# A change to a kernel

A Trainium2 kernel in Tile. Each change is traced through the code before it is run; then its result is given, and at the end why.

## The inputs

From the reference program:

~~~python
D_MODEL = 2048
BATCH = 1
SEQ = 256
DEPTH = 2
N_META = 16
D_MIX = 2 * D_MODEL
EPS = 1e-6
POOL_WIDTH = D_MIX // 4
POOL_WINDOWS = (2, 4, 8, 16)
POOL_GROUP = POOL_WIDTH // 4
SSD_WIDTH = D_MIX // 2
SSD_HEADDIM = 64
SSD_HEADS = SSD_WIDTH // SSD_HEADDIM
SSD_GROUPS = 4
SSD_STATE = 128
SSD_CONV = 4
SSD_CHUNK = 128
SSD_CONV_DIM = SSD_WIDTH + 2 * SSD_GROUPS * SSD_STATE
ATTN_WIDTH = D_MIX // 4
ATTN_HEADDIM = 128
ATTN_HEADS = ATTN_WIDTH // ATTN_HEADDIM
ATTN_KV_HEADS = 2
IDX_HEADS = 16
IDX_HEADDIM = 64
INDEX_TOPK = 256
Q_BLOCK = 128
ROPE_THETA = 500000.0
ROPE_FRACTION = 4
SPLIT_SIZES = (POOL_WIDTH, POOL_WIDTH,
               SSD_WIDTH, SSD_CONV_DIM, SSD_HEADS,
               ATTN_HEADS * ATTN_HEADDIM,
               ATTN_KV_HEADS * ATTN_HEADDIM,
               ATTN_KV_HEADS * ATTN_HEADDIM,
               ATTN_WIDTH,
               IDX_HEADS * IDX_HEADDIM, IDX_HEADDIM, IDX_HEADS)
D_IN = sum(SPLIT_SIZES)
_drawn_inputs = setup_inputs
def setup_inputs(seed: int = 0) -> dict:
    key = jax.random.key(seed)
    ks = jax.random.split(key, 14)
    f = jnp.float32
    x = jax.random.normal(ks[0], (BATCH, SEQ, D_MODEL), f)
    meta_tokens = jax.random.normal(ks[1], (N_META, D_MODEL), f)
    pre_norm_w = 1.0 + 0.1 * jax.random.normal(ks[2], (DEPTH, D_MODEL), f)
    post_norm_w = 1.0 + 0.1 * jax.random.normal(ks[3], (DEPTH, D_MODEL), f)
    w_in = jax.random.normal(ks[4], (DEPTH, D_MODEL, D_IN), f) * D_MODEL ** -0.5
    pool_w = jax.random.normal(ks[5], (DEPTH, len(POOL_WINDOWS), POOL_GROUP, POOL_GROUP), f) * POOL_GROUP ** -0.5
    pool_scale = 1.0 + 0.1 * jax.random.normal(ks[6], (DEPTH, POOL_WIDTH), f)
    conv_w = jax.random.normal(ks[7], (DEPTH, SSD_CONV, SSD_CONV_DIM), f) * SSD_CONV ** -0.5
    conv_b = 0.01 * jax.random.normal(ks[8], (DEPTH, SSD_CONV_DIM), f)
    dt0 = jnp.exp(jax.random.uniform(ks[9], (DEPTH, SSD_HEADS), f)
                  * (math.log(0.1) - math.log(0.001)) + math.log(0.001))
    dt_bias = dt0 + jnp.log(-jnp.expm1(-dt0))
    a_log = jnp.log(jax.random.uniform(ks[10], (DEPTH, SSD_HEADS), f, minval=1.0, maxval=16.0))
    d_skip = 1.0 + 0.1 * jax.random.normal(ks[11], (DEPTH, SSD_HEADS), f)
    ssd_norm_w = 1.0 + 0.1 * jax.random.normal(ks[12], (DEPTH, SSD_WIDTH), f)
    w_out = jax.random.normal(ks[13], (DEPTH, D_MIX, D_MODEL), f) * D_MIX ** -0.5
    return {'x': x, 'meta_tokens': meta_tokens, 'pre_norm_w': pre_norm_w, 'post_norm_w': post_norm_w,
            'w_in': w_in, 'pool_w': pool_w, 'pool_scale': pool_scale, 'conv_w': conv_w, 'conv_b': conv_b,
            'dt_bias': dt_bias, 'a_log': a_log, 'd_skip': d_skip, 'ssd_norm_w': ssd_norm_w, 'w_out': w_out}
def setup_inputs(seed=0):
    import zlib
    import numpy as np
    out = dict(_drawn_inputs(seed))
    spreads = {}
    factors = {'conv_b': 4.119}
    for name, (base, spread) in spreads.items():
        noise = np.random.default_rng([zlib.crc32(name.encode()), seed]).standard_normal(out[name].shape)
        drawn = base * np.exp(spread * noise) if base else spread * noise
        out[name] = __import__('jax').numpy.asarray(drawn.astype(out[name].dtype))
    for name, factor in factors.items():
        out[name] = (out[name] * factor).astype(out[name].dtype)
    return out
~~~

## The kernel

This version passes the check below. Parts that the changes do not touch are left out, as marked.

~~~python
import math
from contextlib import ExitStack
import numpy as np
import concourse.bass as bass
import concourse.tile as tile
from concourse import mybir
from concourse._compat import with_exitstack
F32 = mybir.dt.float32
F32R = mybir.dt.float32r
AF = mybir.ActivationFunctionType
OP = mybir.AluOpType
AX = mybir.AxisListType
PSUM = bass.MemoryType.PSUM
DRAM = bass.MemoryType.DRAM
P = 128
T = 272
NM = 16
DM = 2048
EPS = 1e-6
NEG = -1.0e30
# ... lines 21 to 27 stand in the diff
               "dt": 7168, "q": 7200, "k": 8224, "v": 8480, "ag": 8736, "iq": 9760,
               "ik": 10784, "iw": 10848}
        self.off = off
        b = []
        def add(kind, i, s0, s1=None):
            s1 = s0 + P if s1 is None else s1
            b.append((kind, i, (s0, s1)))
# ... lines 35 to 47 left out
        for i in range(4):
            add("pv", i, off["pv"] + 256 * i)
            add("pg", i, off["pg"] + 256 * i)
        self.blocks = b
        cols = []
        for _, _, ss in b:
            for s in ss:
                cols.append(np.arange(s, s + P))
        self.cols = np.concatenate(cols)
PLAN = Plan()
QSIDE = ("iq", "q", "ag", "z", "pg")
RAWB, HIB = 5, 6
UPDG = (3, 5, 7)
# ... lines 61 to 66 stand in the diff
KF = 0.375 * K1
@with_exitstack
def hybrid(ctx: ExitStack, tc: tile.TileContext, I, out, dbg=None, layers=2):
    nc = tc.nc
    dbg = dbg or {}
    const = ctx.enter_context(tc.tile_pool(name="const", bufs=1))
    slots = ctx.enter_context(tc.tile_pool(name="slots", bufs=1))
    wraw = ctx.enter_context(tc.tile_pool(name="wraw", bufs=RAWB))
    wsp = ctx.enter_context(tc.tile_pool(name="wsp", bufs=HIB))
    pr = ctx.enter_context(tc.tile_pool(name="pr", bufs=9))
    wk = ctx.enter_context(tc.tile_pool(name="wk", bufs=1))
    sm = ctx.enter_context(tc.tile_pool(name="sm", bufs=2))
    psg = ctx.enter_context(tc.tile_pool(name="psg", bufs=2, space=PSUM))
    psa = ctx.enter_context(tc.tile_pool(name="psa", bufs=4, space=PSUM))
    dram = ctx.enter_context(tc.tile_pool(name="dram", bufs=1, space=DRAM))
    ctx.enter_context(tc.manual_schedule())
    V, A, G, TE = nc.vector, nc.scalar, nc.gpsimd, nc.tensor
    def pair(name):
# ... lines 85 to 90 stand in the diff
    def bc(ap, shape):
        return ap.to_broadcast(shape)
    gens = []
    def spawn(g, delay=0):
        gens.append([delay, g])
    def tick():
        for e in list(gens):
            if e[0] > 0:
                e[0] -= 1
                continue
            try:
                e[0] = (next(e[1]) or 1) - 1
            except StopIteration:
                gens.remove(e)
    blocks = PLAN.blocks
    nblk = len(blocks)
    NLEAD = 2
    seq = []
    for l in range(layers):
        for q in range(4):
            seq.append(("m", l, 0, q))
# ... lines 112 to 121 stand in the diff
    his, los = {}, {}
    def load(upto):
# ... lines 124 to 132 stand in the diff
    def split(j):
        while hpos[0] < min(j, len(hseq)):
            i = hpos[0]
            w, h = hseq[i]
            load(w + RAWB)
            r = raws[w]
            hi = wsp.tile([P, 2, r.shape[2]], F32R, name=f"wh{i}", tag="wh", bufs=HIB)
            A.copy(hi, r[:, 2 * h:2 * h + 2])
            his[i] = hi
            hpos[0] += 1
        while opos[0] < min(j - 1, len(hseq)):
            i = opos[0]
            w, h = hseq[i]
            r = raws[w]
# ... lines 147 to 153 stand in the diff
        split(cur[0] + HIB)
        hi, lo = his.pop(cur[0]), los.pop(cur[0])
        cur[0] += 1
        for c, o in enumerate(outs):
            o = o[:, c0:T]
            for k2 in range(2):
                k = 2 * half + k2
                w_h, w_l = hi[:, k2, c * P:(c + 1) * P], lo[:, k2, c * P:(c + 1) * P]
                TE.matmul(o, w_h, u[:, 0, k, c0:T], start=first and k == 0, stop=False)
                TE.matmul(o, w_h, u[:, 1, k, c0:T], start=False, stop=False)
                TE.matmul(o, w_l, u[:, 0, k, c0:T], start=False, stop=last and k == 3)
# ... lines 165 to 167 left out
    def gemm_t(outs, m, first, last):
        for half in range(2):
            split(cur[0] + HIB)
            hi, lo = his.pop(cur[0]), los.pop(cur[0])
# ... lines 172 to 216 left out
    for i in range(2):
        t = const.tile([P, 2, 16 + T], F32, name=f"xpad{i}")
        G.memset(t[:, :, 0:16], 0.0)
        xpad.append(t)
    ikh = const.tile([P, 2, T], F32R, name="ikh")
# ... lines 222 to 229 stand in the diff
    def next_xpad():
        xpi[0] ^= 1
        return xpad[xpi[0]]
    h1d = dram.tile([4, P, 4, T], F32, name="h1d", tag="h1d")
    SHQ = [i ^ 16 for i in range(32)]
    SHI = [(i ^ 8) if i < 16 else i for i in range(32)]
    NB = (16, P, P)
    TB = ((0, 16), (16, 144), (144, 272))
    def layer(L, hs):
        t0 = 0 if L == 0 else NM
        last = L == layers - 1
        TQ = T - t0
        pa = par[:, L]
        if L == 0:
            SU, SA, SS, SP_ = (0, 1, 2, 3), (4, 5), (6, 7, 8, 9), (10, 11)
        else:
            SU, SA, SS, SP_ = (4, 5, 6, 7), (8, 9), (0, 1, 2, 3), (10, 11)
        SO, SR = (SU[0], SU[1]), (SU[2], SU[3])
        done = set()
        def until(key):
            while key not in done:
                yield 1
# ... lines 252 to 255 left out
        def make_u(i, k0, k1):
            h, u = hsl(i), us[i]
            for k in range(k0, k1):
                pw = pa[:, PRE + 4 * i + k:PRE + 4 * i + k + 1]
# ... lines 260 to 269 left out
        def g_r():
# ... lines 271 to 281 left out
            TE.matmul(ps[:, :T], ones, acc[:, 0], start=True, stop=True)
            v = acc[:, 0]
            V.tensor_scalar(v, ps[:, :T], 1.0 / DM, EPS, op0=OP.mult, op1=OP.add)
            rsqrt(G, r, v, acc[:, 1])
            dump(f"r{L}", r)
            for i in (2, 3):
                G.tensor_tensor(rope[:, i], rope[:, i], r, op=OP.mult)
            done.add("r")
            yield 4
            for i in (0, 1):
                G.tensor_tensor(rope[:, i], rope[:, i], r, op=OP.mult)
        r = wk.tile([P, T], F32, name=f"r{L}", tag="r")
        rope = wk.tile([P, 4, T], F32, name=f"rope{L}", tag="rope")
        scm = wk.tile([P, 1088], F32, name="scm", tag="yg")
# ... lines 296 to 309 stand in the diff
            t = pair("ropet")
            for i, p_ in enumerate(ps if isinstance(ps, list) else [ps[:, :nch]]):
                p_ = p_[:, None, :] if isinstance(ps, list) else p_
                m = p_.shape[1]
                V.stream_shuffle(t[:, i:i + m, c0:T], p_[:, :, c0:T], SHI if idx else SHQ)
                V.tensor_tensor(dst[:, i:i + m, c0:T], p_[:, :, c0:T], bc(rope[:, b:b + 1, c0:T], [P, m, n]), op=OP.mult)
            G.tensor_tensor(t[:, :nch, c0:T], t[:, :nch, c0:T], bc(rope[:, b + 1:b + 2, c0:T], [P, nch, n]), op=OP.mult)
            G.tensor_tensor(dst[:, :nch, c0:T], dst[:, :nch, c0:T], t[:, :nch, c0:T], op=OP.add)
# ... lines 318 to 320 left out
        def evac_r(dst, ps, nch, c0):
            V.tensor_tensor(dst, ps[:, :nch, c0:T], bc(r[:, None, c0:T], [P, nch, T - c0]), op=OP.mult)
        iw = wk.tile([P, 2, 16], F32, name="iw", tag="iw")
        dt = wk.tile([P, 3, 32], F32, name="dt", tag="dt")
        cs = wk.tile([P, 3, 32], F32, name="cs", tag="cs")
        wd = wk.tile([P, 2, 32], F32, name="wd", tag="wd")
        dec = wk.tile([P, 32], F32, name="dec", tag="dec")
        csd = dram.tile([32, T], F32, name=f"csd{L}", tag=f"csd{L}")
        def post_misc(ps):
            yield from until("r")
# ... lines 331 to 346 stand in the diff
            yield 1
            A.copy(ikh[0:64, 0], ikp[0:64, 1])
# ... lines 349 to 356 stand in the diff
            def st(name):
                return sm.tile([P, 3, 32], F32, name=name, tag=name, bufs=1)
            h_ = [wk.tile([P, n], F32, name="dtw", tag=tag) for n, tag in ((256, "bt"), (T, "cbm"))]
            n_, w_, z_, z2 = (t[:, o:o + 96].rearrange("p (b h) -> p b h", b=3) for t in h_ for o in (0, 96))
            x_, p_ = st("sx"), st("sp")
            ae = sm.tile([P, 1, 32], F32, name="ae", tag="ae", bufs=1)
            V.tensor_tensor(x_, dx[:, :, 0:32], bc(dtc[:, L, 0:1], [P, 3, 32]), op=OP.add)
            V.scalar_tensor_tensor(n_, x_, -1.0, x_, op0=OP.mult, op1=OP.min)
            A.activation(w_, n_, AF.Exp)
            A.activation(ae[:, 0], dtc[:, L, 1], AF.Exp)
# ... lines 367 to 373 left out
                V.scalar_tensor_tensor(p_, p_, 1.0 / c, z2, op0=OP.add, op1=OP.mult)
            yield 1
            for c in (9, 7, 5, 3):
                V.scalar_tensor_tensor(p_, p_, 1.0 / c, z2, op0=OP.add, op1=OP.mult)
            V.scalar_tensor_tensor(p_, p_, 1.0, z_, op0=OP.add, op1=OP.mult)
            V.tensor_scalar(n_, x_, 0.0, None, op0=OP.max)
            V.scalar_tensor_tensor(dt, p_, 2.0, n_, op0=OP.mult, op1=OP.add)
            da = st("sda")
            V.scalar_tensor_tensor(da, dt, -1.0, bc(ae, [P, 3, 32]), op0=OP.mult, op1=OP.mult)
# ... lines 383 to 391 stand in the diff
            pct = aux("pct")
            for b, (s0, s1) in enumerate(TB):
# ... lines 394 to 411 stand in the diff
        mixS, mixP = [None] * 4, []
        def mix_out(mix, f, c0, n):
            m, c = mix
            A.copy(m[:, 0, c:c + n, c0:T], f)
            V.tensor_tensor(m[:, 1, c:c + n, c0:T], f, m[:, 0, c:c + n, c0:T].bitcast(F32), op=OP.subtract)
        def post_iq(i, ps):
            yield from until("r")
            qr = pair("iqr")
            rope_v(qr, ps, 2, t0, True)
            done.add(("ev", "iq", i))
            yield 2
            qh = pr.tile([P, 2, T], F32R, name="iqh", tag="pair")
# ... lines 424 to 434 left out
            for c in range(3):
                if c < 2:
# ... lines 437 to 441 left out
                    s1 = pair("s1")[:, :, 0:144]
# ... lines 443 to 449 left out
                if pend is not None:
                    h0, p1, p2 = pend
                    for j in range(2):
                        for b, s in ((0, p1), (1, p2)):
                            _, _, m0, m1 = SEG[b]
# ... lines 455 to 465 left out
            if i == 3:
# ... lines 467 to 477 left out
                done.add("mb")
        def post_k(i, ps):
            rope_v(kT, ps, 2, 0, False)
            done.add(("ev", "k", i))
            yield 2
            done.add("k")
        def post_v(i, ps):
# ... lines 485 to 503 stand in the diff
            pl = aux("pl")
            TE.matmul(pl[:, 0:144], qr[:, c, 16:144], kT[:, kv, 0:144], start=True, stop=True)
            TE.matmul(pl[:, 144:416], qr[:, c, 144:272], kT[:, kv], start=True, stop=True)
            segs = [(0, 144, P), (144, 416, P)]
            if t0 == 0:
                TE.matmul(pl[0:16, 416:432], qr[:, c, 0:16], kT[:, kv, 0:16], start=True, stop=True)
                segs.append((416, 432, 16))
            SC = 128.0 ** -0.5
            V.scalar_tensor_tensor(lg[:, 0:416], pl[:, 0:416], SC, mb[:, 0:416], op0=OP.mult, op1=OP.add)
            if t0 == 0:
                V.scalar_tensor_tensor(lg[0:16, 416:432], pl[0:16, 416:432], SC, mb[0:16, 416:432],
                                       op0=OP.mult, op1=OP.add)
            nm = [sm.tile([P, 1], F32, name="nm", tag=f"nm{j}") for j in range(len(segs))]
            su = [sm.tile([P, 1], F32, name="su", tag=f"su{j}") for j in range(len(segs))]
            for j, (a0, a1, n) in enumerate(segs):
                V.tensor_reduce(nm[j][0:n], lg[0:n, a0:a1], op=OP.max, axis=AX.X, negate=True)
            yield 1
            for j, (a0, a1, n) in enumerate(segs):
                A.activation(lg[0:n, a0:a1], lg[0:n, a0:a1], AF.Exp, bias=nm[j][0:n], accum_out=su[j][0:n])
# ... lines 523 to 559 stand in the diff
            done.add(("ev", "q", i))
            ot = pair("ot")
            att[i] = ot
            yield 2
            for s in ("k", "v", "mb"):
                yield from until(s)
            h0, h1 = head(i, 0, qr, ot), head(i, 1, qr, ot)
            spawn(h0)
            spawn(h1, 2)
        def gate(ps, c0, key):
            g_ = pair("gate")
            evac_r(g_[:, :, c0:T], ps, 2, c0)
            done.add(("ev",) + key)
            yield 1
            A.activation(g_[:, :, c0:T], g_[:, :, c0:T], AF.Silu)
            yield 1
            return g_
# ... lines 577 to 584 stand in the diff
            dump_m(f"mixA{L}_{i}", g_)
            mix_out((mixA[i // 2], 2 * (i % 2)), g_[:, :, t0:T], t0, 2)
            done.add(f"mixA{i}")
        sd = {}
        def conv(x, dst, ch):
            for c in range(2):
                w = pa[:, CW + 4 * ch[c]:CW + 4 * ch[c] + 4]
                A.activation(dst[:, c], x[:, c, 13:13 + T], AF.Identity, scale=w[:, 0:1],
                             bias=pa[:, CB + ch[c]:CB + ch[c] + 1])
            yield 1
            for c in range(2):
                w = pa[:, CW + 4 * ch[c]:CW + 4 * ch[c] + 4]
# ... lines 597 to 601 left out
        def post_xs(i, ps):
# ... lines 603 to 605 left out
            done.add(("ev", "xs", i))
            yield 1
            if j == 0:
                if g:
                    yield from until(f"y{g - 1}")
                yield from until("cs")
                if g == 0:
                    for a_ in range(4):
# ... lines 614 to 621 stand in the diff
                s["yg"] = wk.tile([P, 4, T], F32, name="yg", tag="yg")
            else:
                while len(sd[g]["x"]) < 1:
                    yield 1
            s = sd[g]
# ... lines 627 to 667 stand in the diff
                sl = slice(16 + b * P, 144 + b * P)
# ... lines 669 to 681 stand in the diff
            H = wk.tile([P, 2, 8, 64], F32, name="H", tag="H")
# ... lines 683 to 691 stand in the diff
            M = slots.tile([P, 8, T], F32, name="M", tag=f"S{SP_[1]}")
            s["M"] = M
            for c in range(4):
                spawn(decay(g, c, M, csb, cbm, cT), c)
            yield 1
            V.tensor_tensor(H[:, 1].rearrange("p h d -> p (h d)"), H[:, 1].rearrange("p h d -> p (h d)"), p1, op=OP.add)
        def decay(g, c, M, csb, cbm, cT):
            hh = slice(2 * c, 2 * c + 2)
            for h in range(2 * c, 2 * c + 2):
                hg = 8 * g + h
                for b in range(2):
                    sl = slice(16 + b * P, 144 + b * P)
# ... lines 704 to 720 left out
        def ssd_y(g, c):
            s = sd[g]
            M, H, csb, xdt = s["M"], s["H"], s["csb"], s["xdt"]
            py = aux("py")
            if t0 == 0:
                for j in range(2):
                    h = 2 * c + j
                    TE.matmul(py[64 * j:64 * j + 64, 0:16], xdt[0:16, 0, h], M[0:16, h, 0:16], start=True, stop=True)
            for b in range(2):
                sl = slice(16 + b * P, 144 + b * P)
                for j in range(2):
                    h = 2 * c + j
                    TE.matmul(py[64 * j:64 * j + 64, sl], xdt[:, 1 + b, h], M[:, h, sl], start=True, stop=False)
                for j in range(2):
                    h = 2 * c + j
                    TE.matmul(py[64 * j:64 * j + 64, sl], H[:, b, h], csb[:, h, sl], start=False, stop=True)
            V.scalar_tensor_tensor(s["yg"][:, c, t0:], s["x"][c // 2][:, c % 2, t0:],
                                   pa[:, DSK + 4 * g + c:DSK + 4 * g + c + 1], py[:, t0:T], op0=OP.mult, op1=OP.add)
# ... lines 739 to 746 stand in the diff
                yield from until(f"M{g}_{c}")
                yield 1
                ssd_y(g, c)
# ... lines 750 to 752 left out
            q = pair("ysq")
            A.activation(q[:, :, t0:], ysl, AF.Square)
            G.tensor_tensor(q[:, 0, t0:], q[:, 0, t0:], q[:, 1, t0:], op=OP.add)
            if j == 0:
                s["q"] = q
                done.add(f"q{g}")
# ... lines 759 to 769 left out
            rsqrt(G, rg, v, q[:, 1, t0:])
            yield 3
            for c in range(4):
                V.scalar_tensor_tensor(yg[:, c, t0:], yg[:, c, t0:], pa[:, NW + 4 * g + c:NW + 4 * g + c + 1], rg,
                                       op0=OP.mult, op1=OP.mult)
            dump_m(f"mixS{L}_{g}", yg)
            m = slots.tile([P, 2, 4, T], F32R, name=f"mixS{L}_{g}", tag=f"S{SS[g]}")
            mixS[g] = m
# ... lines 778 to 787 stand in the diff
            done.add(("ev", "pv", i))
            if i == 0:
# ... lines 790 to 796 stand in the diff
                G.tensor_tensor(nx[:, :, lo:], src[:, :, lo:], src[:, :, lo - d:16 + T - d], op=OP.add)
# ... lines 798 to 812 stand in the diff
            if i == 0:
                for s in SP_:
                    mixP.append(slots.tile([P, 2, 4, T], F32R, name=f"mixP{L}_{s}", tag=f"S{s}"))
            while i not in pl_:
                yield 1
# ... lines 818 to 825 stand in the diff
        post = {"iq": post_iq, "k": post_k, "v": post_v, "q": post_q, "ag": post_ag,
                "xs": post_xs, "BC": post_BC, "z": post_z, "pv": post_pv, "pg": post_pg}
        def banks(ps):
            return ps if isinstance(ps, list) else [ps[:, c] for c in range(2)]
        lead = [psg.tile([P, 2, 512], F32, name=f"g{L}iq{b}", tag="g") for b in range(2)]
        pm = aux(f"gm{L}")
        spawn(g_r())
        def upd(p):
            if L:
                updates[L - 1](p)
                done.add(f"upd{p}")
# ... lines 837 to 860 left out
        spawn(post_misc(pm))
# ... lines 862 to 864 left out
        for kind, i, _ in blocks[NLEAD:]:
            c0 = t0 if kind in QSIDE else 0
            if (kind, i) == ("iq", 2):
                ps = [aux(f"g{L}iq2_{c}") for c in range(2)]
            else:
                pk = prev.pop(0)
                while ("ev",) + pk not in done:
                    tick()
# ... lines 873 to 878 stand in the diff
            if not isinstance(ps, list):
                prev.append((kind, i))
        mixes = [(mixA[0], ("mixA0", "mixA1")), (mixA[1], ("mixA2", "mixA3"))]
        mixes += [(mixS[g], (f"mixS{g}",)) for g in range(4)]
        mixes += [(mixP[0], ("mixP0", "mixP1")), (mixP[1], ("mixP2", "mixP3"))]
        ot = [slots.tile([P, 8, T], F32, name=f"o{L}_{i}", tag=f"S{s}") for i, s in enumerate(SO)]
        res = [slots.tile([P, 8, T], F32, name=f"res{L}_{i}", tag=f"S{s}") for i, s in enumerate(SR)]
        acc = wk.tile([P, 2, T], F32, name="acc", tag="H")
        fin = {}
        def post_o(b, ps):
            o = ot[b // 4][:, 2 * (b % 4):2 * (b % 4) + 2]
            s = acc if b == 0 else pair("osq")
# ... lines 891 to 900 left out
            if b == 1:
                for i in range(4):
                    src = I["xT"][i] if L == 0 else h1d[i]
                    nc.sync.dma_start(res[i // 2][:, 4 * (i % 2):4 * (i % 2) + 4, t0:], src[:, :, t0:])
            if b == 6:
                G.tensor_tensor(acc[:, 0, t0:], acc[:, 0, t0:], acc[:, 1, t0:], op=OP.add)
                yield 3
                fin["pn"] = aux("pno")
                TE.matmul(fin["pn"][:, t0:T], ones, acc[:, 0, t0:], start=True, stop=False)
        for b in range(8):
            ps = psg.tile([P, 2, 512], F32, name=f"go{L}{b}", tag="g")
            for q in range(8):
                m, keys = mixes[q]
# ... lines 914 to 919 stand in the diff
                    tick()
        while gens:
            tick()
        pn, s = fin["pn"], fin["s"]
        for k in range(2):
            TE.matmul(pn[:, t0:T], ones, s[:, k, t0:], start=False, stop=(k == 1))
        v = acc[:, 0, t0:]
        r2 = wk.tile([P, T], F32, name=f"r2{L}", tag="r")[:, t0:]
# ... lines 928 to 945 left out
    for L in range(layers):
        h = layer(L, h)
def _pack(inputs):
    f = np.float32
    g = {k: np.asarray(v) for k, v in inputs.items()}
    def tiles(v):
        return np.swapaxes(v.reshape(2, -1, P), 1, 2)
    h = np.concatenate([g["meta_tokens"], g["x"][0]], axis=0)
# ... lines 954 to 956 left out
    misc = np.zeros((2, DM, P), f)
# ... lines 958 to 960 left out
    wm = misc.reshape(2, 4, 4, P, P).transpose(0, 1, 3, 2, 4)
    nb = len(PLAN.blocks)
    wi = w[:, :, PLAN.cols].reshape(2, 4, 4, P, nb, 256).transpose(0, 4, 1, 3, 2, 5)
# ... lines 964 to 977 stand in the diff
    s = np.arange(T)
    i = np.arange(P)
    m1 = np.where(s[None, :144] <= 16 + i[:, None], 0, NEG)
    m2 = np.where(s[None, :] <= 144 + i[:, None], 0, NEG)
    m0 = np.where(s[None, :16] <= i[:, None], 0, NEG)
    mask = np.concatenate([m1, m2, m0], axis=1).astype(f)
    def rope(half, d):
        inv = np.power(f(500000.0), -(np.arange(half, dtype=f) * f(2.0) / f(2 * half)))
        ang = s.astype(f)[:, None] * inv[None, :]
        c, sn = np.cos(ang).T, np.sin(ang).T
        co, si = np.ones((d, T), f), np.zeros((d, T), f)
        co[:half], co[half:2 * half] = c, c
        si[:half], si[half:2 * half] = -sn, sn
        return np.tile(co, (P // d, 1)), np.tile(si, (P // d, 1))
# ... lines 992 to 1007 left out
~~~

## The check

Each version is built for the chip and then run in the instruction-level simulator with its race detector on. The run must end, and the outputs must be finite and agree with the reference within bounds. A version can fail by a data race, a semaphore race, a deadlock, NaN or inf, wrong values, a read of memory that it has not written, or a refusal by the build. The simulator fills memory that was never written with NaN and refuses most reads of bytes that still belong to an earlier tile. Tile gives a tile its slot at its first write; tiles of one tag take their slots in the order in which the code first writes them, while other ready work may be reordered; a deadlock over slots is found when the kernel is built.

## Change 1, to the kernel above

~~~diff
--- before.py
+++ after.py
@@ -21,7 +21,8 @@
 SEG = ((16, 144, 0, 144), (144, 272, 144, 416))
 NCONV = 24
 PRE, POST, CW, CB, NW, PSC, DSK = 0, 16, 32, 128, 152, 168, 176
-NPAR = 192
+MSK = 192
+NPAR = 193
 class Plan:
     def __init__(self):
         off = {"pv": 0, "pg": 1024, "z": 2048, "xs": 4096, "B": 6144, "C": 6656,
@@ -61,6 +62,7 @@
 SQV = (3, 6)
 PVW = (2, 2, 2, 3)
 IQW = 2
+PLQ = 1
 I32 = mybir.dt.int32
 RSQ = float(0x5F1FFFF9)
 K1, K2 = 0.703952253, 2.38924456
@@ -85,6 +87,10 @@
         return pr.tile([P, 2, T], F32, name=name, tag="pair")
     def aux(name):
         return psa.tile([P, 512], F32, name=name, tag="a")
+    def rep8(ap):
+        return bc(ap[:, None, :], [ap.shape[0], 8, 16])
+    def by8(ap):
+        return ap.rearrange("p (e s) -> p e s", e=8)
     def dump(name, ap):
         if name in dbg:
             nc.gpsimd.dma_start(dbg[name], ap)
@@ -112,10 +118,16 @@
             seq += [("i", l, b, q) for b in range(NLEAD)]
         seq += [("i", l, b, q) for b in range(NLEAD, nblk) for q in range(4)]
         seq += [("o", l, b, q) for b in range(8) for q in range(8)]
+        for i in range(4):
+            if i < 3:
+                j = seq.index(("i", l, [b[:2] for b in blocks].index(("pv", i + 1)), PLQ))
+            else:
+                j = seq.index(("o", l, 0, PLQ))
+            seq.insert(j + 1, ("p", l, i, 0))
     hseq, j = [], 0
     while j < len(seq):
         n = 1 + NLEAD if seq[j][0] == "m" else 1
-        hseq += [(j + i, h) for h in range(2) for i in range(n)]
+        hseq += [(j + i, h) for h in range(1 if seq[j][0] == "p" else 2) for i in range(n)]
         j += n
     raws = {}
     lpos, hpos, opos, cur = [0], [0], [0], [0]
@@ -124,9 +136,9 @@
         while lpos[0] < min(upto, len(seq)):
             kind, l, b, q = seq[lpos[0]]
             n = P if kind == "m" else 256
-            src = {"m": I["wm"], "i": I["wi"], "o": I["wo"]}[kind]
-            src = src[l, q] if kind == "m" else src[l, b, q]
-            r = wraw.tile([P, 4, n], F32, name=f"wr{lpos[0]}", tag="wr")
+            src = {"m": I["wm"], "i": I["wi"], "o": I["wo"], "p": I["plw"]}[kind]
+            src = src[l, q] if kind == "m" else src[l, b] if kind == "p" else src[l, b, q]
+            r = wraw.tile([P, src.shape[1], n], F32, name=f"wr{lpos[0]}", tag="wr")
             nc.sync.dma_start(r, src)
             raws[lpos[0]] = r
             lpos[0] += 1
@@ -147,7 +159,7 @@
             lo = wsp.tile([P, 2, r.shape[2]], F32R, name=f"wl{i}", tag="wl", bufs=HIB - 1)
             V.tensor_tensor(lo, r[:, 2 * h:2 * h + 2], his[i].bitcast(F32), op=OP.subtract)
             los[i] = lo
-            if h:
+            if h or seq[w][0] == "p":
                 raws.pop(w)
             opos[0] += 1
     def gemm_h(outs, u, half, c0, first, last):
@@ -222,8 +234,8 @@
     ikl = const.tile([P, 2, T], F32R, name="ikl")
     G.memset(ikh.bitcast(F32), 0.0)
     G.memset(ikl.bitcast(F32), 0.0)
-    cst = const.tile([P, 3, P], F32, name="cst")
-    ident, ones, tri = cst[:, 0], cst[:, 1], cst[:, 2]
+    cst = const.tile([P, 4, P], F32, name="cst")
+    ident, ones, tri, tri8 = (cst[:, i] for i in range(4))
     dtc = const.tile([P, 2, 2, 32], F32, name="dtc")
     pfix = const.tile([P, 4, 16], F32, name="pfix")
     xpi = [0]
@@ -296,14 +308,15 @@
         sc, mb = scm[:, 0:416], scm[:, 432:864]
         kvt = wk.tile([P, 1536], F32, name="kvt", tag="xdt")
         kT = kvt[:, 0:544].rearrange("p (c t) -> p c t", c=2)
-        vS = kvt[:, 544:544 + 768].rearrange("p (b d) -> p b d", b=3)
+        vh = kvt[:, 544:1056].rearrange("p (b d) -> p b d", b=2).bitcast(F32R)
+        v0 = kvt[:, 1056:1312].bitcast(F32R)
+        vl = wk.tile([P, 2, 256], F32R, name="vl", tag="vl")
         def early():
             nc.gpsimd.dma_start(rope, I["rope"])
             if L == 0:
                 nc.gpsimd.dma_start(dtc, I["dtc"])
                 nc.gpsimd.dma_start(pfix, I["pfix"])
             nc.gpsimd.dma_start(mb, I["mask"])
-            G.memset(vS[:, 0], 0.0)
         def rope_v(dst, ps, nch, c0, idx):
             b = 2 if idx else 0
             n = T - c0
@@ -331,16 +344,17 @@
             ps3 = ps[:, None, :]
             mt = pair("mt")
             V.tensor_tensor(mt[0:64, 0], ps[0:64, :T], r[0:64], op=OP.mult)
+            V.tensor_copy(by8(mt[0:48, 1, 0:128]), rep8(mt[0:48, 0, 0:16]))
             ikp = pair("ikp")
             rope_v(ikp, ps3, 1, 0, True)
             yield 1
             A.copy(ikh[64:128, 1], ikp[64:128, 0])
             ptr = aux("ptr")
             pv_ = ptr[:, 0:144].rearrange("p (b c) -> p b c", b=3)
-            for b, (s0, s1) in enumerate(TB):
-                TE.transpose(pv_[0:s1 - s0, b], mt[0:48, 0, s0:s1], ident[0:48, 0:48])
+            TE.transpose(pv_[:, 0], mt[0:48, 1, 0:128], ident[0:48, 0:48])
+            for b in (1, 2):
+                TE.transpose(pv_[:, b], mt[0:48, 0, TB[b][0]:TB[b][1]], ident[0:48, 0:48])
             dx = sm.tile([P, 3, 48], F32, name="dx", tag="dx", bufs=1)
-            G.memset(dx, 0.0)
             G.dma_start(ikp[0:64, 1], ikp[64:128, 0])
             yield 1
             G.tensor_tensor(ikl[64:128, 1], ikp[64:128, 0], ikh[64:128, 1].bitcast(F32), op=OP.subtract)
@@ -349,8 +363,7 @@
             yield 1
             V.tensor_tensor(ikl[0:64, 0], ikp[0:64, 1], ikh[0:64, 0].bitcast(F32), op=OP.subtract)
             done.add("ik")
-            V.tensor_copy(dx[0:16, 0], pv_[0:16, 0])
-            V.tensor_copy(dx[:, 1:3], pv_[:, 1:3])
+            V.tensor_copy(dx, pv_)
             V.tensor_scalar(iw, dx[:, 1:3, 32:48], 2.0 ** -5, None, op0=OP.mult)
             done.add("iw")
             yield 16
@@ -383,9 +396,9 @@
             yield 1
             yield 1
             pcs = aux("pcs")
-            for b in range(3):
-                n = NB[b]
-                TE.matmul(pcs[0:n, 32 * b:32 * b + 32], tri[0:n, 0:n], da[0:n, b], start=True, stop=True)
+            TE.matmul(pcs[:, 0:32], tri8[0:16], da[0:16, 0], start=True, stop=True)
+            for b in (1, 2):
+                TE.matmul(pcs[:, 32 * b:32 * b + 32], tri, da[:, b], start=True, stop=True)
             for b in range(2):
                 n = NB[b]
                 TE.matmul(pcs[:, 96 + 32 * b:128 + 32 * b], ones[0:n, :], da[0:n, b], start=True, stop=True)
@@ -394,18 +407,16 @@
                 n = s1 - s0
                 TE.matmul(pct[0:32, s0:s1], da[0:n, b], tri[0:n, 0:n], start=True, stop=True)
             yield 1
-            V.tensor_copy(cs[0:16, 0], pcs[0:16, 0:32])
-            V.tensor_copy(cs[:, 1:3], pcs[:, 32:96].rearrange("p (b h) -> p b h", b=2))
-            V.tensor_tensor(wd[0:16, 0], pcs[0:16, 96:128], cs[0:16, 0], op=OP.subtract)
-            V.tensor_tensor(wd[:, 1], pcs[:, 128:160], cs[:, 1], op=OP.subtract)
-            A.activation(wd[0:16, 0], wd[0:16, 0], AF.Exp)
-            A.activation(wd[:, 1], wd[:, 1], AF.Exp)
+            V.tensor_copy(cs, pcs[:, 0:96].rearrange("p (b h) -> p b h", b=3))
+            V.tensor_tensor(wd, pcs[:, 96:160].rearrange("p (b h) -> p b h", b=2), cs[:, 0:2], op=OP.subtract)
+            A.activation(wd, wd, AF.Exp)
             A.activation(dec, pcs[:, 128:160], AF.Exp)
             cst_ = pr.tile([32, T], F32, name="csT", tag="pair")
             V.tensor_copy(cst_, pct[0:32, :T])
             dump(f"dt{L}", dt.rearrange("p a b -> p (a b)"))
             dump(f"cs{L}", cst_)
             yield 1
+            G.tensor_scalar(wd[:, 0], wd[:, 0], pa[:, MSK:MSK + 1], None, op0=OP.mult)
             G.dma_start(csd, cst_)
             done.add("cs")
         mixA = [slots.tile([P, 2, 4, T], F32R, name=f"mixA{L}_{i}", tag=f"S{s}") for i, s in enumerate(SA)]
@@ -485,19 +496,27 @@
             vt = pair("vt")
             evac_r(vt, ps, 2, 0)
             done.add(("ev", "v", i))
+            vr = pair("vr")
+            for c in range(2):
+                G.tensor_copy(by8(vr[:, c, 0:128]), rep8(vt[:, c, 0:16]))
             yield 1
             pv = aux("pv")
             pv2 = aux("pv2")
             for c in range(2):
-                TE.transpose(pv2[0:16, c * P:c * P + P], vt[:, c, 0:16], ident)
+                TE.transpose(pv2[:, c * P:c * P + P], vr[:, c, 0:128], ident)
                 for b in range(2):
                     TE.transpose(pv[:, b * 256 + c * P:b * 256 + c * P + P], vt[:, c, 16 + P * b:16 + P * b + P], ident)
-            A.copy(vS[0:16, 0], pv2[0:16, 0:256])
-            A.copy(vS[:, 1:3], pv.rearrange("p (b d) -> p b d", b=2))
+            pvb = pv.rearrange("p (b d) -> p b d", b=2)
+            msk = pa[:, MSK:MSK + 1]
+            A.activation(v0, pv2[:, 0:256], AF.Copy, scale=msk)
+            A.copy(vh, pvb)
+            yield 1
+            V.scalar_tensor_tensor(v0[64:96], pv2[64:96, 0:256], msk[64:96], v0[64:96].bitcast(F32),
+                                   op0=OP.mult, op1=OP.subtract)
+            V.tensor_tensor(vl, pvb, vh.bitcast(F32), op=OP.subtract)
             done.add("v")
         att = {}
-        pti = [0]
-        pTs = []
+        pTs = {}
         def head(i, c, qr, ot):
             kv = (2 * i + c) // 4
             lg = pr.tile([P, 432], F32, name="lg", tag="pair")
@@ -523,37 +542,60 @@
             yield 1
             for j, (a0, a1, n) in enumerate(segs):
                 V.reciprocal(nm[j][0:n], su[j][0:n])
-                G.tensor_scalar(lg[0:n, a0:a1], lg[0:n, a0:a1], nm[j][0:n], None, op0=OP.mult)
+            lr = pr.tile([P, 3, 128], F32, name="lr", tag="pair")
+            for j, (a0, a1, n) in enumerate(segs):
+                G.tensor_scalar(by8(lr[0:n, j]), rep8(lg[0:n, a0:a0 + 16]), nm[j][0:n], None, op0=OP.mult)
+                if j < 2:
+                    G.tensor_scalar(lg[:, a0 + 16:a1], lg[:, a0 + 16:a1], nm[j], None, op0=OP.mult)
             yield 2
             pt1 = aux("pt1")
             pt2 = aux("pt2")
+            TE.transpose(pt1[:, 0:128], lr[:, 0], ident)
+            TE.transpose(pt1[:, 128:256], lr[:, 1], ident)
             if t0 == 0:
-                TE.transpose(pt1[0:16, 0:16], lg[0:16, 416:432], ident[0:16, 0:16])
-            TE.transpose(pt1[0:16, 16:144], lg[:, 0:16], ident)
-            TE.transpose(pt1[0:16, 144:272], lg[:, 144:160], ident)
+                TE.transpose(pt1[:, 256:272], lr[0:16, 2], ident[0:16, 0:16])
             TE.transpose(pt2[:, 0:128], lg[:, 16:144], ident)
             TE.transpose(pt2[:, 128:256], lg[:, 160:288], ident)
             TE.transpose(pt2[:, 256:384], lg[:, 288:416], ident)
-            if not pTs:
-                for tag in ("xdd", "H"):
-                    t = wk.tile([P, 656], F32, name="pT", tag=tag)
-                    G.memset(t[:, 0:T], 0.0)
-                    pTs.append(t)
-            pti[0] ^= 1
-            pT = pTs[pti[0]]
-            A.copy(pT[0:16, t0:T], pt1[0:16, t0:T])
-            A.copy(pT[:, T:656], pt2[:, 0:384])
-            yield 1
+            if c == 0:
+                pTs[i] = slots.tile([P, 2176], F32R, name="pT", tag=f"S{SP_[i % 2]}")
+            pT = pTs[i]
+            p0 = pT[:, 0:512].rearrange("p (b c q) -> p b c q", b=2, c=2)
+            pm = pT[:, 512:544].rearrange("p (c q) -> p c q", c=2)
+            ph, pl_ = (pT[:, o:o + 768].rearrange("p (b c q) -> p b c q", b=3, c=2) for o in (544, 1312))
+            pts = [(p0[:, :, c], pt1[:, 0:256].rearrange("p (b q) -> p b q", b=2))]
+            if t0 == 0:
+                pts.append((pm[:, c], pt1[:, 256:272]))
+            for d, x in pts:
+                A.copy(d, x)
+            pt2 = pt2[:, 0:384].rearrange("p (b q) -> p b q", b=3)
+            A.copy(ph[:, :, c], pt2)
+            yield 1
+            for d, x in pts:
+                V.tensor_tensor(d[32:64], x[32:64], d[32:64].bitcast(F32), op=OP.subtract)
+            V.tensor_tensor(pl_[:, :, c], pt2, ph[:, :, c].bitcast(F32), op=OP.subtract)
+            done.add(f"p{i}_{c}")
+            if c == 0:
+                return
+            yield from until(f"p{i}_0")
+            yield 1
+            ds = slice(kv * P, (kv + 1) * P)
             o = aux("po")
-            vh = vS[:, :, kv * P:(kv + 1) * P]
-            TE.matmul(o[:, t0:144], vh[:, 0], pT[:, t0:144], start=True, stop=False)
-            TE.matmul(o[:, 16:144], vh[:, 1], pT[:, 272:400], start=False, stop=True)
-            TE.matmul(o[:, 144:272], vh[:, 0], pT[:, 144:272], start=True, stop=False)
-            TE.matmul(o[:, 144:272], vh[:, 1], pT[:, 400:528], start=False, stop=False)
-            TE.matmul(o[:, 144:272], vh[:, 2], pT[:, 528:656], start=False, stop=True)
-            yield 1
-            A.copy(ot[:, c, t0:T], o[:, t0:T])
-            done.add(f"o{i}_{c}")
+            TE.matmul(o, v0[:, ds], pT[:, 0:512], start=True, stop=False)
+            for b, (q0, q1) in enumerate(((0, 512), (512, 768))):
+                h, l = (pT[:, x + q0:x + q1] for x in (544, 1312))
+                oo = o[:, b * 256:512]
+                TE.matmul(oo, vh[:, b, ds], h, start=False, stop=False)
+                TE.matmul(oo, vh[:, b, ds], l, start=False, stop=False)
+                TE.matmul(oo, vl[:, b, ds], h, start=False, stop=b == 1)
+            if t0 == 0:
+                om = aux("pom")
+                TE.matmul(om[:, 0:32], v0[:, ds], pT[:, 512:544], start=True, stop=True)
+            yield 1
+            A.copy(ot[:, :, 16:].rearrange("p c (b q) -> p c b q", b=2), o.rearrange("p (b c q) -> p c b q", b=2, c=2))
+            if t0 == 0:
+                A.copy(ot[:, :, 0:16], om[:, 0:32].rearrange("p (c q) -> p c q", c=2))
+            done.add(f"o{i}")
         def post_q(i, ps):
             qr = pair("qr")
             rope_v(qr, ps, 2, t0, False)
@@ -577,8 +619,7 @@
         def post_ag(i, ps):
             g_ = yield from gate(ps, t0, ("ag", i))
             yield 1
-            for c in range(2):
-                yield from until(f"o{i}_{c}")
+            yield from until(f"o{i}")
             ot = att.pop(i)
             G.tensor_tensor(g_[:, :, t0:T], g_[:, :, t0:T], ot[:, :, t0:T], op=OP.mult)
             yield 1
@@ -614,8 +655,7 @@
                         yield from until(f"mixA{a_}")
                 s = sd[g] = {"x": []}
                 s["xdt"] = wk.tile([P, 3, 8, 64], F32, name="xdt", tag="xdt")
-                s["xdd"] = wk.tile([P, 2, 8, 64], F32, name="xdd", tag="xdd")
-                G.memset(s["xdd"][:, 0], 0.0)
+                s["xdd"] = wk.tile([P, 3, 512], F32R, name="xdd", tag="xdd")
                 s["csb"] = slots.tile([P, 8, T], F32, name="csb", tag=f"S{SP_[0]}")
                 nc.gpsimd.dma_start(s["csb"], csd[8 * g:8 * g + 8].rearrange("h t -> (h t)").partition_broadcast(P)
                                     .rearrange("p (h t) -> p h t", h=8))
@@ -627,41 +667,53 @@
             x = pair("xs")
             s["x"].append(x)
             yield from conv(xp, x, (4 * g + 2 * j, 4 * g + 2 * j + 1))
+            xr = pair("xr")
+            for c in range(2):
+                G.tensor_copy(by8(xr[:, c, 0:128]), rep8(x[:, c, 0:16]))
             yield 1
             px = aux("px")
             px0 = aux("px0")
             for c in range(2):
-                TE.transpose(px0[0:16, c * P:c * P + P], x[:, c, 0:16], ident)
+                TE.transpose(px0[:, c * P:c * P + P], xr[:, c, 0:128], ident)
                 for b in range(2):
                     TE.transpose(px[:, b * 256 + c * P:b * 256 + c * P + P], x[:, c, 16 + b * P:16 + b * P + P], ident)
             yield 1
             xdt, xdd = s["xdt"], s["xdd"]
             h0, hg = 4 * j, 8 * g + 4 * j
             hsl_ = slice(h0, h0 + 4)
-            V.tensor_tensor(xdt[0:16, 0, hsl_], px0[0:16, 0:256].rearrange("p (h d) -> p h d", h=4),
-                            bc(dt[0:16, 0, hg:hg + 4].unsqueeze(2), [16, 4, 64]), op=OP.mult)
+            V.tensor_tensor(xdt[:, 0, hsl_], px0[:, 0:256].rearrange("p (h d) -> p h d", h=4),
+                            bc(dt[:, 0, hg:hg + 4].unsqueeze(2), [P, 4, 64]), op=OP.mult)
             for b in range(2):
                 V.tensor_tensor(xdt[:, 1 + b, hsl_], px[:, b * 256:b * 256 + 256].rearrange("p (h d) -> p h d", h=4),
                                 bc(dt[:, 1 + b, hg:hg + 4].unsqueeze(2), [P, 4, 64]), op=OP.mult)
-            G.tensor_tensor(xdd[0:16, 0, hsl_], xdt[0:16, 0, hsl_],
-                            bc(wd[0:16, 0, hg:hg + 4].unsqueeze(2), [16, 4, 64]), op=OP.mult)
-            G.tensor_tensor(xdd[:, 1, hsl_], xdt[:, 1, hsl_],
-                            bc(wd[:, 1, hg:hg + 4].unsqueeze(2), [P, 4, 64]), op=OP.mult)
+            x0 = xr[:, 0, 0:256]
+            x1 = xdd[:, 2, 256 * j:256 * j + 256]
+            for b, d in ((0, x0), (1, x1.bitcast(F32))):
+                G.tensor_tensor(d.rearrange("p (h d) -> p h d", h=4), xdt[:, b, hsl_],
+                                bc(wd[:, b, hg:hg + 4].unsqueeze(2), [P, 4, 64]), op=OP.mult)
+            yield 1
+            h0_, h1_ = (xdd[:, b, 256 * j:256 * j + 256] for b in range(2))
+            A.copy(h0_, x0)
+            A.copy(h1_, x1.bitcast(F32))
+            yield 1
+            V.tensor_tensor(h0_[32:64], x0[32:64], h0_[32:64].bitcast(F32), op=OP.subtract)
+            V.tensor_tensor(x1, x1.bitcast(F32), h1_.bitcast(F32), op=OP.subtract)
             done.add(f"xdd{g}_{j}")
         def post_BC(g, ps):
             s = sd[g]
             x = pair("BC")
-            bt = wk.tile([P, 2, P], F32, name="bt", tag="bt")
+            bt = wk.tile([P, 3, P], F32R, name="bt", tag="bt")
             xp = next_xpad()
             evac_r(xp[:, :, 16:], ps, 2, 0)
             done.add(("ev", "BC", g))
-            G.memset(bt[:, 0], 0.0)
             yield 1
             yield from conv(xp, x, (16 + g, 20 + g))
-            yield 1
+            br = pair("br")[:, 0, 0:128]
             bT, cT = x[:, 0], x[:, 1]
+            G.tensor_copy(by8(br), rep8(bT[:, 0:16]))
+            yield 1
             pb = aux("pb")
-            TE.transpose(pb[0:16, 0:P], bT[:, 0:16], ident)
+            TE.transpose(pb[:, 0:P], br, ident)
             TE.transpose(pb[:, P:2 * P], bT[:, 16:144], ident)
             pc = aux("pc")
             for b in range(2):
@@ -669,13 +721,14 @@
                 TE.matmul(pc[:, b * P:(b + 1) * P], bT[:, sl], cT[:, sl], start=True, stop=True)
             if t0 == 0:
                 TE.matmul(pc[0:16, 256:272], bT[:, 0:16], cT[:, 0:16], start=True, stop=True)
-            A.copy(bt[0:16, 0], pb[0:16, 0:P])
-            A.copy(bt[:, 1], pb[:, P:2 * P])
+            A.copy(bt[:, 0:2], pb[:, 0:2 * P].rearrange("p (b n) -> p b n", b=2))
             cbm = wk.tile([P, T], F32, name="cbm", tag="cbm")
             V.tensor_tensor(cbm[:, 16:].rearrange("p (b l) -> p b l", b=2),
                             pc[:, 0:256].rearrange("p (b l) -> p b l", b=2), bc(tri[:, None], [P, 2, P]), op=OP.mult)
             if t0 == 0:
                 V.tensor_tensor(cbm[0:16, 0:16], pc[0:16, 256:272], tri[0:16, 0:16], op=OP.mult)
+            V.tensor_tensor(bt[64:96, 0], pb[64:96, 0:P], bt[64:96, 0].bitcast(F32), op=OP.subtract)
+            V.tensor_tensor(bt[:, 2], pb[:, P:2 * P], bt[:, 1].bitcast(F32), op=OP.subtract)
             for j in range(2):
                 yield from until(f"xdd{g}_{j}")
             yield 1
@@ -683,9 +736,11 @@
             s["H"] = H
             xdd = s["xdd"]
             p0 = aux("pst0")
-            TE.matmul(p0, bt[:, 0], xdd[:, 0].rearrange("p h d -> p (h d)"), start=True, stop=True)
+            TE.matmul(p0, bt[:, 0], xdd[:, 0], start=True, stop=True)
             p1 = aux("pst1")
-            TE.matmul(p1, bt[:, 1], xdd[:, 1].rearrange("p h d -> p (h d)"), start=True, stop=True)
+            TE.matmul(p1, bt[:, 1], xdd[:, 1], start=True, stop=False)
+            TE.matmul(p1, bt[:, 1], xdd[:, 2], start=False, stop=False)
+            TE.matmul(p1, bt[:, 2], xdd[:, 1], start=False, stop=True)
             A.copy(H[:, 0].rearrange("p h d -> p (h d)"), p0)
             G.tensor_tensor(H[:, 1], H[:, 0], bc(dec[:, 8 * g:8 * g + 8].unsqueeze(2), [P, 8, 64]), op=OP.mult)
             csb = s["csb"]
@@ -739,8 +794,6 @@
         def post_z(i, ps):
             g, j = i // 2, i % 2
             zg = yield from gate(ps, t0, ("z", i))
-            if i == 7:
-                load_plw(0)
             s = sd[g]
             yg = s["yg"]
             for c in (2 * j, 2 * j + 1):
@@ -778,10 +831,7 @@
             yield 1
             mix_out((m, 0), yg[:, :, t0:], t0, 4)
             done.add(f"mixS{g}")
-        pl_, plw = {}, {}
-        def load_plw(i):
-            plw[i] = sm.tile([P, 2, 256], F32, name="plw", tag="plw", bufs=1)
-            nc.sync.dma_start(plw[i], I["plw"][L, i])
+        pl_, ys = {}, {}
         def post_pv(i, ps):
             x = next_xpad()
             evac_r(x[:, :, 16:], ps, 2, 0)
@@ -790,7 +840,6 @@
                 yield from until("y3")
             w = 2 << i
             d, src = 1, x
-            pw = plw.pop(i)
             while d < w:
                 lo = 16 - (w - 2 * d)
                 nx = wk.tile([P, 2, 16 + T], F32, name="pw", tag="xdt" if d in (1, 4) else "xdd")
@@ -798,15 +847,29 @@
                 src, d = nx, 2 * d
             G.tensor_tensor(src[:, :, 16:32], src[:, :, 16:32], bc(pfix[:, i:i + 1], [P, 2, 16]), op=OP.mult)
             yield PVW[i]
-            y = pair("py_")
-            V.scalar_tensor_tensor(y, src[:, :, 16:], 1.0 / w, x[:, :, 16:], op0=OP.mult, op1=OP.subtract)
-            yield 1
-            o_ = []
-            for c in range(2):
-                o = aux("ppo")
+            y, yh = (pr.tile([P, 2, T], F32R, name="py_", tag="pair") for _ in range(2))
+            V.scalar_tensor_tensor(y.bitcast(F32), src[:, :, 16:], 1.0 / w, x[:, :, 16:], op0=OP.mult, op1=OP.subtract)
+            yield 1
+            A.copy(yh, y.bitcast(F32))
+            yield 1
+            V.tensor_tensor(y, y.bitcast(F32), yh.bitcast(F32), op=OP.subtract)
+            ys[i] = (yh, y)
+            yield 1
+            done.add(f"ys{i}")
+        def pool_mm(i):
+            while f"ys{i}" not in done:
+                tick()
+            split(cur[0] + HIB)
+            hi, lo = his.pop(cur[0]), los.pop(cur[0])
+            cur[0] += 1
+            yh, yl = ys.pop(i)
+            o_ = [aux("ppo") for _ in range(2)]
+            for c, o in enumerate(o_):
                 for k in range(2):
-                    TE.matmul(o[:, t0:T], pw[:, k, c * P:(c + 1) * P], y[:, k, t0:], start=(k == 0), stop=(k == 1))
-                o_.append(o)
+                    w_h, w_l = (w[:, k, c * P:(c + 1) * P] for w in (hi, lo))
+                    TE.matmul(o[:, t0:T], w_h, yh[:, k, t0:], start=k == 0, stop=False)
+                    TE.matmul(o[:, t0:T], w_h, yl[:, k, t0:], start=False, stop=False)
+                    TE.matmul(o[:, t0:T], w_l, yh[:, k, t0:], start=False, stop=k == 1)
             pl_[i] = o_
         def post_pg(i, ps):
             g_ = yield from gate(ps, t0, ("pg", i))
@@ -818,8 +881,6 @@
             for c in range(2):
                 V.scalar_tensor_tensor(g_[:, c, t0:], pl_[i][c][:, t0:T], pa[:, PSC + 2 * i + c:PSC + 2 * i + c + 1],
                                        g_[:, c, t0:], op0=OP.mult, op1=OP.mult)
-            if i < 3:
-                load_plw(i + 1)
             dump_m(f"mixP{L}_{i}", g_)
             mix_out((mixP[i // 2], 2 * (i % 2)), g_[:, :, t0:], t0, 2)
             done.add(f"mixP{i}")
@@ -873,6 +934,8 @@
                 ps = psg.tile([P, 2, 512], F32, name=f"g{L}{kind}{i}", tag="g")
             for q in range(4):
                 gemm_q(banks(ps), us[q], c0, q == 0, q == 3)
+                if kind == "pv" and i and q == PLQ:
+                    pool_mm(i - 1)
                 if q == 3:
                     spawn(post[kind](i, ps))
                 tick()
@@ -914,6 +977,8 @@
                 while b == 0 and not all(k in done for k in keys):
                     tick()
                 gemm_q(banks(ps), m, t0, q == 0, q == 7)
+                if b == 0 and q == PLQ:
+                    pool_mm(3)
                 if q == 7:
                     spawn(post_o(b, ps))
                 if (b, q) != (7, 7):
@@ -964,14 +1029,17 @@
     wo = np.concatenate([g["w_out"][:, 3072:], g["w_out"][:, 1024:3072], g["w_out"][:, :1024]], axis=1)
     wo = wo.reshape(2, 8, 4, P, 8, 256).transpose(0, 4, 1, 3, 2, 5)
     cw = g["conv_w"].transpose(0, 2, 1).reshape(2, NCONV, P, 4).transpose(0, 2, 1, 3).reshape(2, P, 96)
+    rows = ((np.arange(P) % 32 < 16) & (np.arange(P) < 96)).astype(f)[:, None]
     par = np.concatenate([tiles(g["pre_norm_w"]), tiles(g["post_norm_w"]), cw, tiles(g["conv_b"]),
                           tiles(g["ssd_norm_w"]), tiles(g["pool_scale"]),
-                          tiles(np.repeat(g["d_skip"], 64, axis=1))], axis=2)
+                          tiles(np.repeat(g["d_skip"], 64, axis=1)),
+                          np.broadcast_to(rows, (2, P, 1))], axis=2)
     par = par.transpose(1, 0, 2)
     dtc = np.broadcast_to(np.stack([g["dt_bias"], g["a_log"]], axis=1)[None], (P, 2, 2, 32))
     pwr = g["post_norm_w"][1:2]
     plw = g["pool_w"].reshape(2, 4, 2, P, 256).transpose(0, 1, 3, 2, 4)
-    cst = np.stack([np.eye(P), np.ones((P, P)), np.triu(np.ones((P, P)))], axis=1).astype(f)
+    cst = np.stack([np.eye(P), np.ones((P, P)), np.triu(np.ones((P, P))),
+                    np.tile(np.triu(np.ones((16, 16))), (8, 8))], axis=1).astype(f)
     t = np.arange(16)
     pfix = np.stack([(2 << i) / np.minimum(t + 1, 2 << i) for i in range(4)]).astype(f)
     pfix = np.broadcast_to(pfix[None], (P, 4, 16))
~~~

### Trace

1. The hunks in order.
 - Constants: `MSK = 192`, `NPAR = 193`, `PLQ = 1`. New helpers `rep8` and `by8`.
 - Weight stream: four "p" entries per layer, one half each; `load` sizes raws by `src.shape[1]`; `split` pops a "p" raw after half 0.
 - `cst` gains a fourth plane, `tri8`.
 - `vS` becomes `vh` and `v0` inside `kvt`, plus a new tile `vl` (tag "vl").
 - `post_misc`: 16-row block replicated over 128 rows; `cs` and `wd` whole; `wd[:, 0]` masked.
 - `post_v` and `head`: F32R split; `lr` in "pair"; `pT` moves from tags "xdd"/"H" to slots `SP_`; one joint output `o{i}`.
 - `post_xs`, `post_BC`: `xdd` becomes [P, 3, 512], `bt` becomes [P, 3, P], both F32R; pair tiles `xr`, `br`.
 - Pool: the `plw` tile goes; `pool_mm` consumes the stream.
 - `_pack`: the mask column and the tiled triangle.

2. `par` columns: 16 + 16 + 96 + 24 + 16 + 8 + 16 = 192, and the mask makes 193, at index 192 = `MSK`. The mask is one on rows 0–15, 32–47 and 64–79.

3. Does the stream stay in step? Within `for l`, the "p" entry is inserted just after ("i", l, pv i+1, q=1). `gemm_q` consumes two halves, then `pool_mm(i - 1)` consumes one at `cur[0]`. For i = 3 the entry follows ("o", l, 0, 1), where `pool_mm(3)` is called. `plw` is [2, 4, P, 2, 256], so `I["plw"][l, b]` is [P, 2, 256] and half 0 reads `r[:, 0:2]`. `if h or seq[w][0] == "p"` frees the raw. In step.

4. Can `pool_mm` spin for ever? It ticks until `ys{i}`. `post_pv(i)` was spawned at its own q = 3, two blocks earlier, and for i = 0 waits for y3 from earlier blocks. `mixP3` is first needed at q = 7 of b = 0, after `pool_mm(3)` at q = 1. No cycle in the printed waits.

5. Dt path. `mt[0:48, 1, 0:128]` is filled from `mt[0:48, 0, 0:16]` before the transpose to [128, 48]. `pv_` is written in all three blocks on 128 rows, so dropping `G.memset(dx, 0.0)` leaves no hole. `tri8[0:16]` has column m equal to the triangle's column m mod 16, so `cs[:, 0]` is the cumulative sum repeated. `ones[0:16, :]` fills all rows of `pcs[:, 96:128]`, making `wd` finite everywhere. The mask precedes `done.add("cs")`. Correct.

6. The packed 16-key product. `v0` is hi on rows 0–15 and 32–47, lo on 64–79, zero elsewhere; `scale=msk` writes every row, which replaces the removed memset. `p0` is hi except on 32–63, where it is lo. The sum is hi·hi + hi·lo + lo·hi. The [64:96] instruction has one PSUM tensor, and its starts share a quadrant.

7. `head`: `lr[:, 0]` and `lr[:, 1]` are fully written and their transposes fill `pt1[:, 0:256]`; `lr[0:16, 2]` is read only if t0 = 0. `pT` uses 512 + 32 + 768 + 768 = 2080 of 2176 columns. Output columns are (b, c, q): `vh[:, 0]` covers 0:512, `vh[:, 1]` covers 256:512. Columns 0:256 never get stop=True; the Trainium skill's PSUM page says `last_mm` has no observable effect. The start covers all 512 columns, so the bits clear once. Values correct.

8. `pT` in the `SP_` slots: `csb` is first written after `until(f"mixA{a_}")` for all four, and each mixA follows `o{i}`, so the last `pT` reads are already emitted. Closed.

9. SSD. `x0 = xr[:, 0, 0:256]` fits in 272 columns and is rewritten after the transposes of `xr`, a dependency that is tracked. `xdd[:, 0]` is masked through `wd`, with rows 32–63 lo; `bt[64:96, 0]` is lo. `p1` sums three products. All 128 rows of `bt[:, 0]` come from `pb`. Closed.

10. Slot pressure. In `head`, lg0, lr0 and lg1 overlap for about two ticks; lr1 comes after head 0's transposes are emitted. With `qr`, `ot` and a gate that stays within nine pairs. The block order is left out, so the full count cannot be formed.

11. Space, in bytes per partition, from printed tiles only.
 - `slots`: S0 to S11, 12 × 8 × 272 × 4 = 104448.
 - `wraw`: 5 × 4096 = 20480, running 124928.
 - `wsp`: 6 × 2048 + 5 × 2048 = 22528, running 147456.
 - `pr`: 9 × 2176 = 19584, running 167040.
 - `wk`: r 1088, rope 4352, yg 4352, xdt 6144, iw 128, dt 384, cs 384, wd 256, dec 128, H 4096, xdd 6144, bt 1536, cbm 1088, vl 2048, giving 32128; running 199168.
 - `const`: xpad 4608, ikh and ikl 4352, cst 2048, dtc 512, pfix 256, giving 11776; running 210944. `par`, whose allocation is left out but which is indexed `par[:, L]` over 193 columns, 1544; running 212488.
 - `sm`: sx, sp, sda 1152, dx 576, ae 128, giving 1856; running 214344, and a few tens more for nm and su.

12. What is the limit? The Trainium skill's SBUF page gives 224 KiB active less a 16 KiB descriptor scratch, about 208 KiB, or 212992. The kernel issues DMAs from the GpSimd queue, the ones that use that scratch. The printed tiles exceed it by about 1.4 KB.

13. Does the passing version agree? The change adds xdd 2048, bt 512, cst 512 and par 8, while `vl` and the removed `plw` (2 × 256 × 4) cancel: +3080. The earlier printed total is then about 211.3 KB, below 212992 with some 1.7 KB left for unseen tiles. So the passing code is consistent with the limit, and the growth is larger than the room. The reserve is stated only approximately, which leaves some doubt.

14. Weighing: stream order, packing masks, initial writes and waits all close. The one fault found is space, certain on every schedule and met at the build, before any run. The forecast is a refusal for lack of SBUF; if the usable size is a little larger than stated, the version should pass.

Verdict before the run: the build refuses it (chance of passing: 40 in 100).

### Result

The version was refused by the build.

~~~text
ValueError: Not enough space for pool "sm" with 2.3125 kb per partition, max_allocated=0 in MemoryType.SB. There was 0.28125 kb per partition left
  Pool allocated at kernel.py:80
  line 1072, in kernel: hybrid(tc, aps, out)
~~~

## Trying a fix

Steps 11 to 14 found it: the last pool, "sm", needs 2.3125 KB where 0.28125 KB remains, so 2080 bytes must be freed. One raw weight buffer, 4 × 256 × 4 = 4096 bytes, supplies them; `load` and the "wraw" pool both follow `RAWB`.

~~~diff
--- before.py
+++ after.py
@@ -58,5 +58,5 @@
 PLAN = Plan()
 QSIDE = ("iq", "q", "ag", "z", "pg")
-RAWB, HIB = 5, 6
+RAWB, HIB = 4, 6
 UPDG = (3, 5, 7)
 SQV = (3, 6)
~~~

The pools should fit with 0.28125 + 4 - 2.3125 = 1.96875 KB to spare. An "m" group keeps three raws live, below four, and each load still reuses the raw `RAWB` entries earlier, so its wait stands at the same place relative to the splits. What remains is a fault that the refusal hid: a slot deadlock in "pair" or "a", or wrong values from the packed rows. The printed waits close, which favours a pass. Chance of passing: 77 in 100.

The patched version was refused by the build.

~~~text
DOES NOT COMPILE: [INTERNAL_ERROR] [NCC_INLA001] Unhandled exception with message: === BIR verification failed ===
Reason: Instruction output is consumed by FP32r matmult I-2166 but is not rounded to FP32r
Instruction: I-1222
Opcode: TensorTensor
Instruction Source: (TensorTensor: I-1222)Source Kernel "kernel:"File "kernel.py",line 328
Output index: 0
Argument AP:
Access Pattern: [[1536,128],[1,544]]
Offset: 0
Memory Location: {kvt_129}@SB<0,206720>(128x6144)#Internal DebugInfo: <kvt_129||[128, 1536]>
[cut]
~~~

### A second try, on top of the first

The first try's cause held: the space refusal is gone, and a fault it hid shows. The message names an unrounded output consumed by FP32r matmult I-2166: I-1222, a TensorTensor at offset 0 over 544 elements of `kvt`. That is `rope_v` writing float32 `kT` (2 × 272), while `vh` and `v0`, from column 544 on, feed F32R matmuls. The ranges are disjoint, so the verifier likely goes by tile. The change set this off with `bitcast(F32R)`. F32R operands need tiles written only as F32R. Two tiles of the change slip likewise: `x1` in `xdd` and `y` are first written through `bitcast(F32)`. Moving `vl` into `kvt` (1280 columns) frees 2048 bytes; `kT` takes 2176. `x1` fits in `xr[:, 1]`, transposed by then; `y` can be formed in `src`.

~~~diff
--- before.py
+++ after.py
@@ -307,9 +307,9 @@
         scm = wk.tile([P, 1088], F32, name="scm", tag="yg")
         sc, mb = scm[:, 0:416], scm[:, 432:864]
-        kvt = wk.tile([P, 1536], F32, name="kvt", tag="xdt")
-        kT = kvt[:, 0:544].rearrange("p (c t) -> p c t", c=2)
-        vh = kvt[:, 544:1056].rearrange("p (b d) -> p b d", b=2).bitcast(F32R)
-        v0 = kvt[:, 1056:1312].bitcast(F32R)
-        vl = wk.tile([P, 2, 256], F32R, name="vl", tag="vl")
+        kvt = wk.tile([P, 1280], F32R, name="kvt", tag="xdt")
+        kT = wk.tile([P, 2, T], F32, name="kT", tag="kT")
+        vh = kvt[:, 0:512].rearrange("p (b d) -> p b d", b=2)
+        v0 = kvt[:, 512:768]
+        vl = kvt[:, 768:1280].rearrange("p (b d) -> p b d", b=2)
         def early():
             nc.gpsimd.dma_start(rope, I["rope"])
@@ -688,6 +688,6 @@
                                 bc(dt[:, 1 + b, hg:hg + 4].unsqueeze(2), [P, 4, 64]), op=OP.mult)
             x0 = xr[:, 0, 0:256]
-            x1 = xdd[:, 2, 256 * j:256 * j + 256]
-            for b, d in ((0, x0), (1, x1.bitcast(F32))):
+            x1 = xr[:, 1, 0:256]
+            for b, d in ((0, x0), (1, x1)):
                 G.tensor_tensor(d.rearrange("p (h d) -> p h d", h=4), xdt[:, b, hsl_],
                                 bc(wd[:, b, hg:hg + 4].unsqueeze(2), [P, 4, 64]), op=OP.mult)
@@ -695,8 +695,8 @@
             h0_, h1_ = (xdd[:, b, 256 * j:256 * j + 256] for b in range(2))
             A.copy(h0_, x0)
-            A.copy(h1_, x1.bitcast(F32))
+            A.copy(h1_, x1)
             yield 1
             V.tensor_tensor(h0_[32:64], x0[32:64], h0_[32:64].bitcast(F32), op=OP.subtract)
-            V.tensor_tensor(x1, x1.bitcast(F32), h1_.bitcast(F32), op=OP.subtract)
+            V.tensor_tensor(xdd[:, 2, 256 * j:256 * j + 256], x1, h1_.bitcast(F32), op=OP.subtract)
             done.add(f"xdd{g}_{j}")
         def post_BC(g, ps):
@@ -849,9 +849,10 @@
             yield PVW[i]
             y, yh = (pr.tile([P, 2, T], F32R, name="py_", tag="pair") for _ in range(2))
-            V.scalar_tensor_tensor(y.bitcast(F32), src[:, :, 16:], 1.0 / w, x[:, :, 16:], op0=OP.mult, op1=OP.subtract)
-            yield 1
-            A.copy(yh, y.bitcast(F32))
-            yield 1
-            V.tensor_tensor(y, y.bitcast(F32), yh.bitcast(F32), op=OP.subtract)
+            yf = src[:, :, 16:]
+            V.scalar_tensor_tensor(yf, yf, 1.0 / w, x[:, :, 16:], op0=OP.mult, op1=OP.subtract)
+            yield 1
+            A.copy(yh, yf)
+            yield 1
+            V.tensor_tensor(y, yf, yh.bitcast(F32), op=OP.subtract)
             ys[i] = (yh, y)
             yield 1
~~~

Every printed compute write into `kvt`, `xdd` and the `py_` tiles now has an F32R output. Space grows by 128 bytes against 2016 left. `xr` already lived until the last subtraction. `src` is held two steps longer, but `pool_mm` waits for `ys{i}` before the next pool stage can reuse its tag. The remaining risk is another verifier rule, or a fault in the simulated run that both refusals hid. Chance of passing: 77 in 100.

The patched version passed the check.

The pass confirms that both refusals are cured together; no hunk of the second try was run alone, and the patched version was not run on a chip. The loads run one raw less far ahead. Two corrections: in "the last pool, "sm"", PSUM and DRAM pools follow, so it is the last SBUF pool. "written only as F32R" is too wide: the passing kernel has `G.memset(ikh.bitcast(F32), 0.0)` on an F32R tile.

## Why change 1 failed

Two rules decide the case, both read from the build's messages. The slots of all SBUF pools that are open at the same time, here all of the kernel's, must fit together in the partition; the figure of roughly 208 KiB that step 12 uses is the Trainium skill's, from its SBUF page. And an output that an FP32r matmul consumes must be rounded to FP32r; here the build held a float32 write against such a matmul although the two use different columns of one tile.

Before the change the version had about 1 KiB to spare, and `vS`, `xdd`, `bt` and the pool's `y` were float32 tiles in float32 matmuls, so sharing `kvt` between `kT` and `vS` was harmless. The change made the value half F32R and left the key half float32.

On a chip. The build refuses this version, so no program exists and nothing reaches a chip.

The trace in hindsight. Steps 11 to 13 decided the first refusal. Their total of 212488 before `sm` is consistent with the message: 288 left of about 212,800 means about 212,500 used.

Step 11 is false in "a few tens more for nm and su": six tags with two slots each, padded to 32 bytes, take 384. The message's 2368 stands 512 above the step's 1856.

Step 14 is false in "if the usable size is a little larger than stated, the version should pass": the first try made room, and the build still refused. Space was the one fault found because the trace did not ask whether each F32R operand is rounded. Step 9 called the SSD part closed with a float32 write in `xdd`, on columns that are rewritten as F32R before the matmul; whether the build would have refused that one, or the one into the pool's `y`, by itself was not tested.

Step 10 rested on a left-out block order. The patched version's pass bears out, for that version, the stream order, packing and waits of steps 3 to 10.

To carry over. When tiles are widened or given a new tag in a kernel near the SBUF limit, add up each tag's largest tile times its slots, padding each tile to a multiple of 32 bytes per partition, and check whether a new tile fits inside a tag that is already larger. When a matmul operand becomes F32R, give it a tile that no float32 arithmetic writes, even in other columns.
